# A change to a kernel

A Trainium2 kernel in raw Bass. Each change is traced through the code before it is run; then its result is given, and at the end why.

## The inputs

From the reference program:

~~~python
D_MODEL = 1024
BATCH = 1
SEQ = 1024
DEPTH = 1
D_MIX = D_MODEL
D_SGU = D_MIX // 2
SGU_GROUPS = 4
SGU_GROUP_DIM = D_SGU // SGU_GROUPS
CHUNK = 128
N_HEADS = 8
HEAD_DIM = (D_MIX - D_SGU) // N_HEADS
N_KV_HEADS = 2
GQA_GROUP = N_HEADS // N_KV_HEADS
ROT_DIM = HEAD_DIM // 4
ROPE_THETA = 500000.0
IDX_HEADS = 8
IDX_DIM = 64
TOPK_MAX = 256
Q_BLOCK = 128
D_FF = 4 * D_MODEL
EPS = 1e-6
COL_SIZES = (D_SGU, D_SGU,
             N_HEADS * HEAD_DIM,
             N_KV_HEADS * HEAD_DIM,
             N_KV_HEADS * HEAD_DIM,
             IDX_HEADS * IDX_DIM,
             IDX_DIM,
             IDX_HEADS)
D_IN = sum(COL_SIZES)
_first_inputs = first_inputs
_narrow_inputs = first_inputs
RWKV_WIDTH = D_MODEL // 2
RWKV_HEAD = 64
RWKV_HEADS = RWKV_WIDTH // RWKV_HEAD
DECAY_LORA = 64
AAA_LORA = 64
GATE_LORA = 128
LNX_EPS = 64e-5
DECAY_SCALE = math.exp(-0.5)
SSM_WIDTH = D_MODEL // 2
SSM_GROUP = 16
SSM_GROUPS = SSM_WIDTH // SSM_GROUP
SSM_STATE = 64
def setup_inputs(seed=0):
    out = dict(first_inputs(seed))
    for name, value in second_inputs(seed + 1).items():
        if name != "x":
            out[name + "_2"] = value
    return out
def setup_inputs(seed=0):
    import zlib
    import numpy as np
    out = dict(_drawn_inputs(seed))
    spreads = {}
    factors = {}
    for name, (base, spread) in spreads.items():
        noise = np.random.default_rng([zlib.crc32(name.encode()), seed]).standard_normal(out[name].shape)
        drawn = base * np.exp(spread * noise) if base else spread * noise
        out[name] = __import__('jax').numpy.asarray(drawn.astype(out[name].dtype))
    for name, factor in factors.items():
        out[name] = (out[name] * factor).astype(out[name].dtype)
    return out
~~~

## The kernel

This version passes the check below. Parts that the changes do not touch are left out, as marked.

~~~python
from contextlib import ExitStack
import numpy as np
import concourse.bass as bass
from concourse import mybir
P = 128
S = 1024
D = 1024
HALF = 512
KT = D // P
NT = S // P
D_SGU = 512
HEADS = 8
HD = 64
# ... lines 14 to 22 left out
RING = 4
EPS = 1e-6
LNX_EPS = 64e-5
DECAY_SCALE = float(np.exp(-0.5))
# ... lines 27 to 42 left out
    ("inv_freq", 1), ("eps", 1), ("lnx_eps", 1), ("minus_pi", 1),
]
COL_AT = {}
_n = 0
for _name, _k in COLS:
    COL_AT[_name] = (_n, _k)
# ... lines 49 to 55 stand in the diff
for _name, _k in CONSTS:
    CONST_AT[_name] = (_n, _k)
    _n += _k
N_CONSTS = _n
class Signal:
    def __init__(self, nc, ctx, name):
        self.sem = nc.alloc_semaphore(name) if ctx is None else ctx.enter_context(nc.semaphore(name))
# ... lines 63 to 67 left out
        self.sem, self.of, self.base, self.every = of.sem, of, base, every
    def at(self, count):
        return self.of.n + self.base + self.every * count
class Core:
    def __init__(self, nc, ctx, dram):
# ... lines 73 to 75 left out
        self.psum = ctx.enter_context(nc.psum_tensor("psum", [P, 8, HALF], F32))
        self.ring = self.sbuf(ctx, "weight_ring", [P, RING, KT * P])
# ... lines 78 to 82 left out
        self.slab_loaded = [self.flag(f"slab_loaded_{i}") for i in range(RING)]
        self.slab_used = self.flag("slab_used")
        self.slab_high = self.flag("slab_high")
        self.slab_split = self.flag("slab_split")
# ... lines 87 to 89 left out
        self.acc_free = self.flag("acc_free")
# ... lines 91 to 125 left out
    def stay_busy(self, pe, bank, times):
        for _ in range(times):
            pe.matmul(self.psum[:, bank, 0:P], self.const("ident"), self.const("ident"), start=True, stop=True)
# ... lines 129 to 135 left out
    def const(self, name):
        at, n = CONST_AT[name]
        return self.consts[:, at:at + n]
# ... lines 139 to 145 left out
    def wait(self, n=None):
# ... lines 147 to 150 left out
def split(dve, chain, x, high, low):
    sem, value = chain
    dve.tensor_copy(high, x).then_inc(sem, 1)
    dve.wait_ge(sem, value)
    return dve.tensor_tensor(out=low, in0=x, in1=high.bitcast(F32), op=ALU.subtract)
def round_tile(act, K, k, x, high):
    act.activation(high[:, k, :], x[:, k, :], ACT.Copy).then_inc(K.tile_high.sem, 1)
def rest_of_tile(dve, K, high0, k, x, high, low):
    dve.wait_ge(K.tile_high.sem, high0 + k + 1)
    dve.tensor_tensor(out=low[:, k, :], in0=x[:, k, :], in1=high[:, k, :].bitcast(F32), op=ALU.subtract) \
        .then_inc(K.tile_split.sem, 1)
def prefetch(sp, K, after, used0, total):
# ... lines 163 to 165 left out
    for last in range(total - RING, total):
        slot = last % RING
        sp.wait_ge(K.slab_used.sem, used0 + RING + last + 1)
        sp.dma_start(K.ring[:, slot, 0:cols], weights[slot]).then_inc(K.slab_loaded[slot].sem, 16)
def rms_norm(nc, K, ctx, src, tiles, out, gain, bias=None, add=None, size=None, eps="eps",
             side=None, store=None):
# ... lines 172 to 183 left out
                def _(sp):
                    if side:
                        sp.dma_start(side[0], side[1]).then_inc(K.load_done.sem, 16)
                        K.load_done.n += 16
                        sp.wait_ge(K.load_done.sem, K.load_done.n)
                    if store is not None:
                        for t in range(tiles):
                            sp.wait_ge(K.scaled.sem, scaled0 + t + 1)
                            sp.dma_start(store[:, t, :], out[:, t, :]).then_inc(K.store_done.sem, 16)
                        K.store_done.n += 16 * tiles
                        sp.wait_ge(K.store_done.sem, K.store_done.n)
            @block.scalar
            def _(act):
                for p in range(pairs):
                    if p >= 2:
                        act.wait_ge(K.sq_used.sem, used0 + p - 1)
                    act.activation(sq[:, p % 2, :], src[:, 2 * p, :], ACT.Square).then_inc(K.sq_ready.sem, 1)
                act.wait_ge(K.sq_used.sem, used0 + pairs)
                act.activation(root[:], K.psum[:, 4:6, :], ACT.Ln, scale=1.0 / size, bias=K.col(eps)) \
                    .then_inc(K.root_ready.sem, 1)
                act.wait_ge(K.root_ready.sem, root0 + 1)
                act.activation(root[:], root[:], ACT.Exp, scale=-0.5).then_inc(K.scale_ready.sem, 1)
                if bias is not None:
                    for t in range(tiles):
                        act.wait_ge(K.scaled.sem, scaled0 + t + 1)
                        ins = act.activation(out[:, t, :], out[:, t, :], ACT.Identity, bias=bias(t))
                        ins.then_inc(K.act_done.sem, 1)
            @block.tensor
            def _(pe):
                for p in range(pairs):
                    pe.wait_ge(K.pair_summed.sem, pair0 + p + 1)
                    for h in range(2):
                        mm = pe.matmul(K.psum[:, 4 + h, :], K.const("ones"),
                                       sq[:, p % 2, h * HALF:(h + 1) * HALF],
                                       start=(p == 0), stop=(p == pairs - 1))
                    mm.then_inc(K.sq_used.sem, 1)
# ... lines 220 to 240 left out
                def _(pool):
                    for t in range(1, tiles, 2):
                        pool.wait_ge(K.scaled.sem, scaled0 + t + 1)
                        pool.tensor_tensor(out=out[:, t, :], in0=src[:, t, :], in1=add[:, t, :], op=ALU.add)
# ... lines 245 to 255 left out
        def _(sp):
            for to, of in pairs:
                sp.dma_start(to, of).then_inc(K.load_done.sem, 16)
                K.load_done.n += 16
            sp.wait_ge(K.load_done.sem, K.load_done.n)
# ... lines 261 to 277 left out
def opening(nc, K, x, of, cos, sin, room, w_val):
    LATER = 2 * KT
    FIRST_BY_PE, ALTERNATE = KT + 1, 3
    psum = K.psum
    with ExitStack() as ctx:
# ... lines 283 to 291 left out
        used0, loaded0, load0 = K.slab_used.n + RING, [f.n for f in K.slab_loaded], K.load_done.n
        sq0, sq_used0, root0, dve0, act0, pe0 = (f.n for f in (K.sq_ready, K.sq_used, K.root_ready, K.dve_done,
                                                               K.act_done, K.pe_done))
        _, after = K.turn_of_ring()
# ... lines 296 to 303 left out
        def wait_slab(eng, s):
            eng.wait_ge(K.slab_loaded[s % RING].sem, loaded0[s % RING] + 16 * (s // RING + 1))
        with nc.Block() as block:
            @block.sync
            def _(sp):
# ... lines 309 to 314 left out
                for s in range(LATER):
                    if s >= RING:
                        wait_emptied(sp, s - RING)
                    sp.dma_start(K.ring[:, s % RING, :], K.dram["w_ada"][s]).then_inc(K.slab_loaded[s % RING].sem, 16)
                sp.dma_start(w_val, K.dram["w_val"]).then_inc(w_val_landed.sem, 16)
                weights, cols = after
                for slot in range(RING):
                    wait_emptied(sp, LATER - RING + slot)
                    sp.dma_start(K.ring[:, slot, 0:cols], weights[slot]).then_inc(K.slab_loaded[slot].sem, 16)
# ... lines 324 to 363 left out
            def _(dve):
                c = Chain(dve, K.dve_done)
                def add_slab(i):
# ... lines 367 to 369 left out
                    w = K.ring[:, s % RING, :]
# ... lines 371 to 380 left out
                c.step(dve.memset(quarter[:], float(np.pi / 2)))
# ... lines 382 to 385 left out
                reduce_angle(dve, c, sin[:], turns, angle, 0.0)
# ... lines 387 to 407 left out
            def _(act):
# ... lines 409 to 411 left out
                act.sem_inc(K.acc_free.sem, 2)
# ... lines 413 to 427 left out
                act.activation(cos[:], sin[:], ACT.Abs).then_inc(K.act_done.sem, 1)
                act.wait_ge(K.act_done.sem, act0 + 2)
                act.activation(cos[:], cos[:], ACT.Sin, scale=-1.0, bias=quarter[:]).then_inc(K.act_done.sem, 1)
                act.activation(sin[:], sin[:], ACT.Sin).then_inc(K.act_done.sem, 1)
                for h in range(2):
                    act.wait_ge(K.pe_done.sem, pe0 + 2 + h)
                    act.activation(row[:, h * HALF:(h + 1) * HALF], psum[0:1, 2 + h, :], ACT.Copy).then_inc(row_kept.sem, 1)
                for t in (1, 3, 5):
                    shifted(t)
        for f, many in ((landed[0], 16), (landed[1], 16), (K.load_done, 16), (K.slab_used, len(by_pe)), (K.sq_ready, KT),
                        (K.sq_used, KT), (K.pe_done, 4), (K.act_done, 4), (K.root_ready, 2), (row_kept, 2),
                        (w_val_landed, 16), (slab_added, len(by_dve))):
# ... lines 440 to 445 stand in the diff
    high, low = parts
    psum = K.psum
    used0, loaded0 = K.slab_used.n + RING, [f.n for f in K.slab_loaded]
    ahead, after = K.turn_of_ring()
    assert ahead
    with ExitStack() as ctx:
        w_high = K.sbuf(ctx, "weight_high", [P, 2, KT * P], F32R)
        w_low = K.sbuf(ctx, "weight_low", [P, 2, KT * P], F32R)
        turned = room[:, 0:2 * S].rearrange("p (a s) -> p a s", a=2)
        slots = [room[:, 2 * S:3 * S], room[:, 3 * S:4 * S], rot[:, N - 2, :], rot[:, N - 1, :]]
        landed = [K.shared_flag(f"landed_{n}") for n in range(4)]
        landed0 = [f.n for f in landed]
        mod_added, values_made, values_copied = K.shared_flag("mod_added"), K.pe_done, K.dve_done
        LATER = 4 * KT
        high0, split0, tile0, xhigh0, kept0 = K.slab_high.n, K.slab_split.n, K.tile_split.n, K.tile_high.n, K.acc_free.n + 2
        swapped, times_sin, times_cos, rotated = (
            K.flag(n).sem for n in ("rot_swapped", "rot_times_sin", "rot_times_cos", "rotated"))
        def two(bank):
            return psum[:, bank:bank + 2, :].rearrange("p b f -> p (b f)")
        def wait_used(eng, t):
            eng.wait_ge(K.slab_used.sem, used0 + t + 1)
        with nc.Block() as block:
            @block.sync
            def _(sp):
                def load(t):
                    sp.wait_ge(K.slab_split.sem, split0 + t - RING + 1)
                    sp.dma_start(K.ring[:, t % RING, :], weights[t]).then_inc(K.slab_loaded[t % RING].sem, 16)
                for q in range(4):
                    sp.dma_start(slots[q], K.dram["w_ada"][2 * KT + q]).then_inc(landed[q].sem, 16)
                load(RING)
                load(RING + 1)
                for t in range(N):
                    if t + 2 + RING < N:
                        load(t + 2 + RING)
                    for q in range(4 * t + 4, min(4 * t + 8, LATER)):
                        sp.wait_ge(mod_added.sem, mod_added.n + q - 3)
                        sp.dma_start(slots[q % 4], K.dram["w_ada"][2 * KT + q]).then_inc(landed[q % 4].sem, 16)
# ... lines 483 to 498 stand in the diff
                        pe.wait_ge(values_copied.sem, values_copied.n + n - 3)
                    for k in range(KT):
                        mm = pe.matmul(psum[:, 4 + n % 4, 0:136], x[:, k, n * P:(n + 1) * P], w_val[:, k, :],
                                       start=(k == 0), stop=(k == KT - 1))
                    mm.then_inc(values_made.sem, 1)
                for t in range(N):
                    pe.wait_ge(K.slab_split.sem, split0 + t + 1)
                    if t >= 2:
                        pe.wait_ge(K.acc_free.sem, kept0 + t - 1)
                    for k in range(KT):
                        if t == 0:
                            pe.wait_ge(K.tile_split.sem, tile0 + k + 1)
                        at = slice(k * P, (k + 1) * P)
                        for m, (w, v) in enumerate(((w_high, high), (w_high, low), (w_low, high))):
                            for h in range(2):
                                mm = pe.matmul(psum[:, 2 * (t % 2) + h, :], w[:, t % 2, at],
# ... lines 515 to 548 stand in the diff
                        .then_inc(rotated, 1)
                def copy_values(n):
                    dve.wait_ge(values_made.sem, values_made.n + n + 1)
                    dve.tensor_copy(val[:, n, :], psum[:, 4 + n % 4, 0:P])
                    dve.tensor_scalar(w_idx[:, n, :], psum[:, 4 + n % 4, P:P + HEADS], HEADS ** -0.5, None,
                                      op0=ALU.mult).then_inc(values_copied.sem, 1)
                def add_mod(q):
# ... lines 556 to 580 left out
    K.slab_high.n += N
    K.slab_split.n += N
    K.acc_free.n += N
    K.tile_high.n += KT
    for f, many in ((mod_added, LATER), (values_made, NT), (values_copied, NT)) + tuple((f, 16 * LATER // 4) for f in landed):
# ... lines 586 to 594 left out
def index_scores(nc, K, rot, w_idx, score, bits):
    QI, KI, BANKS, RELUS = 5, 9, 4, 3
    steps = [(b, h) for b in SCORED for h in range(HEADS)]
    with ExitStack() as ctx:
# ... lines 599 to 601 left out
        psum = K.psum
# ... lines 603 to 606 left out
        with nc.Block() as block:
            @block.tensor
            def _(pe):
                for i, (b, h) in enumerate(steps):
                    if i >= BANKS:
                        pe.wait_ge(relu_done, i - BANKS + 1)
                    rows, n = slice((h % 2) * HD, (h % 2 + 1) * HD), (b + 1) * P
                    for lo in range(0, n, HALF):
                        w = min(HALF, n - lo)
                        mm = pe.matmul(psum[:, 2 * (i % BANKS) + lo // HALF, 0:w],
                                       rot[rows, QI + h // 2, b * P:(b + 1) * P], rot[rows, KI, lo:lo + w],
                                       start=True, stop=True)
                    mm.then_inc(scores_ready, 1)
            @block.scalar
            def _(act):
                for i, (b, h) in enumerate(steps):
                    act.wait_ge(scores_ready, i + 1)
                    if i >= RELUS:
                        act.wait_ge(score_added, i - RELUS + 1)
                    n = (b + 1) * P
                    act.activation(relu[:, i % RELUS, 0:n], keys(2 * (i % BANKS), n), ACT.Relu, scale=HD ** -0.5) \
                        .then_inc(relu_done, 1)
            @block.vector
            def _(dve):
                for i, (b, h) in enumerate(steps):
                    n = (b + 1) * P
                    s, w = score[:, score_at(b):score_at(b) + n], w_idx[:, b, h:h + 1]
                    dve.wait_ge(relu_done, i + 1)
                    if h == 0:
                        ins = dve.tensor_scalar(s, relu[:, i % RELUS, 0:n], w, None, op0=ALU.mult)
                    else:
                        dve.wait_ge(score_added, i)
                        ins = dve.scalar_tensor_tensor(out=s, in0=relu[:, i % RELUS, 0:n], scalar=w, in1=s,
                                                       op0=ALU.mult, op1=ALU.add)
                    ins.then_inc(score_added, 1)
            @block.gpsimd
            def _(pool):
                for bit in range(31):
                    pool.memset(bits[:, 0, bit:bit + 1], (2 << bit) - 1)
                    pool.memset(bits[:, 1, bit:bit + 1], 1 << bit)
                pool.memset(score[:, 0:score_at(2)], 0.0).then_inc(causal_done, 1)
                pool.wait_ge(causal_done, 1)
                for b in (0, 1):
                    own = score[:, score_at(b) + b * P:score_at(b + 1)]
                    pool.affine_select(out=own, in_=own, pattern=[[-1, P]], compare_op=ALU.is_ge, fill=AWAY,
                                       base=0, channel_multiplier=1).then_inc(causal_done, 1)
                for a, b in enumerate(SCORED):
                    pool.wait_ge(score_added, HEADS * (a + 1))
                    own = score[:, score_at(b) + b * P:score_at(b + 1)]
                    pool.affine_select(out=own, in_=own, pattern=[[-1, P]], compare_op=ALU.is_ge, fill=FAR,
                                       base=0, channel_multiplier=1).then_inc(causal_done, 1)
GATED_SQUARES, GATED_SUM = (5, 6, 9), 0
def select_and_gate(nc, K, parts, merged, score, bits, rot, found):
# ... lines 660 to 668 left out
    ahead, after = K.turn_of_ring()
    assert ahead
    with ExitStack() as ctx:
# ... lines 672 to 676 left out
        w_high = K.sbuf(ctx, "weight_high", [P, 2, KT * P], F32R)
        w_low = K.sbuf(ctx, "weight_low", [P, 2, KT * P], F32R)
# ... lines 679 to 695 left out
        used0, loaded0, load0 = K.slab_used.n, [f.n for f in K.slab_loaded], K.load_done.n
# ... lines 697 to 705 left out
        with nc.Block() as block:
            @block.sync
            def _(sp):
                sp.dma_start(w[:], K.dram["w_spatial"]).then_inc(K.load_done.sem, 16)
                sp.dma_start(bias[:], K.dram["b_spatial"].broadcast_to([P, 4, P])).then_inc(K.load_done.sem, 16)
                for s in range(RING, slabs):
                    sp.wait_ge(K.slab_used.sem, used0 + s + 1)
                    sp.dma_start(K.ring[:, s % RING, :], K.dram["w_u"][s - RING]) \
                        .then_inc(K.slab_loaded[s % RING].sem, 16)
                prefetch(sp, K, after, used0, slabs)
            @block.tensor
            def _(pe):
                def tokens(n, k, first, last):
                    slot, cols, at = k // 2, slice(k % 2 * D_SGU, (k % 2 + 1) * D_SGU), slice(n * P, (n + 1) * P)
                    if n == 0:
                        if k < 4:
                            pe.wait_ge(slab_split, slot + 1)
                        else:
                            pe.wait_ge(K.slab_loaded[slot].sem, loaded0[slot] + 16)
# ... lines 725 to 741 left out
                def gate(t):
                    pe.wait_ge(K.slab_loaded[t].sem, loaded0[t] + 32)
# ... lines 744 to 748 left out
                    pe.wait_ge(slab_split, 2 + t + 1)
# ... lines 750 to 756 left out
                def mix(g):
                    if g == 0:
                        pe.wait_ge(mask_made, 4)
                        pe.wait_ge(normed, NT)
# ... lines 761 to 798 left out
            def _(act):
# ... lines 800 to 818 left out
                def round_slab(slot):
                    act.wait_ge(K.slab_loaded[slot].sem, loaded0[slot] + 16)
                    act.activation(w_high[:, slot, :], K.ring[:, slot, :], ACT.Copy).then_inc(slab_rounded, 1)
                def round_half(t):
                    act.wait_ge(K.slab_used.sem, used0 + RING + 2)
                    act.wait_ge(K.slab_loaded[t].sem, loaded0[t] + 32)
                    act.activation(half_of(t, w_high), K.ring[:, t, 0:HALF], ACT.Copy).then_inc(slab_rounded, 1)
# ... lines 826 to 854 left out
            def _(pool):
# ... lines 856 to 865 left out
                def rest_of_slab(slot):
                    pool.wait_ge(slab_rounded, slot + 1)
                    pool.tensor_tensor(out=w_low[:, slot, :], in0=K.ring[:, slot, :], in1=w_high[:, slot, :].bitcast(F32),
                                       op=ALU.subtract).then_inc(slab_split, 1)
                def rest_of_half(t):
                    pool.wait_ge(slab_rounded, 2 + t + 1)
                    pool.tensor_tensor(out=half_of(t, w_low), in0=K.ring[:, t, 0:HALF], in1=half_of(t, w_high).bitcast(F32),
                                       op=ALU.subtract).then_inc(slab_split, 1)
# ... lines 874 to 1038 left out
def attend(nc, K, rot, val, never, found, out, gated):
# ... lines 1040 to 1058 left out
    with ExitStack() as ctx:
# ... lines 1060 to 1063 left out
        turned = K.sbuf(ctx, "p_turned_sbuf", [P, 2, NT, 2, 4, P])
# ... lines 1065 to 1077 left out
        psum = K.psum
# ... lines 1079 to 1113 left out
        with nc.Block() as block:
# ... lines 1115 to 1222 left out
            def _(act):
# ... lines 1224 to 1232 left out
                def evict(a):
                    act.wait_ge(pv_ready, a + 1)
                    act.activation(y_t[:, a % 2, :], psum[:, VALUES + a % 2, :], ACT.Copy).then_inc(y_evicted, 1)
# ... lines 1236 to 1345 left out
def mix_and_ffn(nc, K, x_twin, room_twin, hid_twin, weights, x_from, w_up, w_down, gain, bias, first, x_dram, kept, out=None):
# ... lines 1347 to 1349 left out
    ahead, after = K.turn_of_ring()
# ... lines 1351 to 1353 left out
    psum = K.psum
    ones = K.const("ones")
    used0, loaded0 = K.slab_used.n + RING, [f.n for f in K.slab_loaded]
# ... lines 1357 to 1369 left out
        for _ in range(many):
# ... lines 1371 to 1386 left out
    for n, (what, _) in enumerate(steps):
# ... lines 1388 to 1391 left out
    with ExitStack() as ctx:
# ... lines 1393 to 1475 left out
        def wait_used(eng, n):
            if n < MIX:
                eng.wait_ge(K.slab_used.sem, used0 + n + 1)
            elif n == MIX:
                wait_product(eng, "p1", 0)
            else:
                wait_product(eng, "p2", n - MIX - 1)
# ... lines 1483 to 1501 left out
        def w_high(n):
            return parts_operand[:, (n % 2) * KT * P:(n % 2 + 1) * KT * P]
        def w_low(n):
# ... lines 1505 to 1510 left out
        with nc.Block() as block:
# ... lines 1512 to 1821 left out
            def _(act):
# ... lines 1823 to 1840 left out
                def round_w(n):
                    act.wait_ge(K.slab_loaded[n % RING].sem, landed(n))
                    wait(act, w_split, 2)
                    wait_used(act, n - 2)
                    act.activation(w_high(n), K.ring[:, n % RING, :], ACT.Copy).then_inc(w_rounded.sem, 1)
# ... lines 1846 to 2550 left out
def shift_and_features(nc, K, normed, h, parts, parts_dram, decay_dram, gate_dram, mag, s5_dram):
# ... lines 2552 to 2554 left out
    N = SHIFT_TILES + GATE_TILES
    psum = K.psum
    used0, loaded0 = K.slab_used.n + RING, [f.n for f in K.slab_loaded]
    high0, split0, tile0, xhigh0 = K.slab_high.n, K.slab_split.n, K.tile_split.n, K.tile_high.n
# ... lines 2559 to 2561 left out
    ahead, after = K.turn_of_ring()
# ... lines 2563 to 2580 left out
    with ExitStack() as ctx:
        def buf(name, shape):
            return K.sbuf(ctx, name, list(shape))
        w_high = K.sbuf(ctx, "weight_high", [P, 2, KT * P], F32R)
        w_low = K.sbuf(ctx, "weight_low", [P, 2, KT * P], F32R)
# ... lines 2586 to 2593 left out
        dt, are, small, em, theta, turns, cos, sin, half, t0, t1, nr, ar, ai, rden, cr, ci = (
# ... lines 2595 to 2641 left out
        def wait_used(eng, n):
            eng.wait_ge(K.slab_used.sem, used0 + n + 1)
# ... lines 2644 to 2680 left out
                    done(("before", j, g), dve.tensor_tensor(out=tmp[:, g, :], in0=run[:, g, :], in1=rate[:, g, :],
                                                             op=ALU.subtract))
# ... lines 2683 to 3116 left out
                    act.wait_ge(dve_sem, dve_at["before", j, g])
# ... lines 3118 to 3191 left out
def rwkv_chunks(nc, K, parts_dram, con, decay, y, bonus, gate, room, more_room, u_tokens, u_dram):
    H, LEVELS = HEADS, 4
    TURNS = 4
    with ExitStack() as ctx:
# ... lines 3196 to 3240 left out
        psum = K.psum
# ... lines 3242 to 3253 left out
        def bank_heads(bank, n=HD):
# ... lines 3255 to 3261 left out
        with nc.Block() as block:
            @block.sync
            def _(sp):
                sp.dma_start(parts[:, 0, 0:BETA_END], parts_dram[0, :, 0:BETA_END]).then_inc(loaded_even, 16)
                sp.dma_start(parts[:, 0, BETA_END:], parts_dram[0, :, BETA_END:]).then_inc(first_ends.sem, 16)
                for n in range(1, NT):
                    if n >= 2:
                        sp.wait_ge(rho_made, n - 1)
                    sp.dma_start(parts[:, n % 2], parts_dram[n]).then_inc(loaded[n % 2], 16)
                    if n == 1:
                        sp.dma_start(u_dram, u_tokens).then_inc(K.store_done.sem, 16)
                sp.wait_ge(K.store_done.sem, K.store_done.n + 16)
                for odd in range(2):
                    sp.wait_ge(loaded[odd], 16 * (NT // 2))
# ... lines 3276 to 3633 left out
                dve.scalar_tensor_tensor(out=centre[:], in0=K.const("head_ones"), scalar=-1.0 / HD,
                                         in1=K.const("ident"), op0=ALU.mult, op1=ALU.add).then_inc(centre_made, 1)
# ... lines 3636 to 3773 left out
            def _(pool):
                ident = K.const("ident")
# ... lines 3776 to 3818 left out
def u2_tokens(nc, K, parts, room, con, decay, decay_dram):
    high, low = parts
    used0, loaded0 = K.slab_used.n, [f.n for f in K.slab_loaded]
    ahead, after = K.turn_of_ring()
    assert ahead and WT == RING
    with ExitStack() as ctx:
        K.sbuf(ctx, "gates_under_way", [P, 2 * S - 18 * CH])
        w_high = K.sbuf(ctx, "u_weight_high", [P, WT, KT * P], F32R)
        K.sbuf(ctx, "table_under_way", [P, 7, S])
        w_low = K.sbuf(ctx, "u_weight_low", [P, WT, KT * P], F32R)
# ... lines 3829 to 3832 left out
        high0, split0, ready0, copied0 = K.slab_high.n, K.slab_split.n, K.pe_done.n, K.act_done.n
        with nc.Block() as block:
            @block.sync
            def _(sp):
                masks = K.dram["r_consts"][:, 0:N_R - S].rearrange("p (k t) -> p k t", t=P)
                chunk_decay = decay_dram.rearrange("k (j o) c -> o k j c", o=2)
                for f in gates_stored:
                    sp.wait_ge(f.sem, f.n)
                for half, rows in enumerate((slice(0, HD), slice(HD, P))):
                    for at, to in ((0, 2 - 2 * half), (2, 2 * half), (4, 4)):
                        many = 2 if at < 4 else N_MASKS - 4
                        sp.dma_start(con[rows, to:to + many], masks[rows, at:at + many, half * CH:(half + 1) * CH]) \
                            .then_inc(K.load_done.sem, 16)
                    sp.dma_start(decay[rows], chunk_decay[half]).then_inc(K.load_done.sem, 16)
                prefetch(sp, K, after, used0, WT)
                sp.wait_ge(table_stored.sem, table_stored.n + 16)
                sp.wait_ge(K.load_done.sem, load0 + 128)
            @block.vector
            def _(dve):
                for n in range(WT):
                    dve.wait_ge(K.slab_loaded[n].sem, loaded0[n] + 16)
                for k in range(KT):
                    at = slice(k * P, (k + 1) * P)
                    x = K.ring[:, :, at]
                    dve.tensor_copy(w_high[:, :, at], x).then_inc(K.slab_high.sem, 1)
                    dve.wait_ge(K.slab_high.sem, high0 + k + 1)
                    dve.tensor_tensor(out=w_low[:, :, at], in0=x, in1=w_high[:, :, at].bitcast(F32),
                                      op=ALU.subtract).then_inc(K.slab_split.sem, 1)
                dve.wait_ge(K.slab_split.sem, split0 + KT)
                dve.sem_inc(K.slab_used.sem, WT)
            @block.tensor
            def _(pe):
                K.stay_busy(pe, 7, 4)
                for k in range(KT):
                    pe.wait_ge(K.slab_split.sem, split0 + k + 1)
                    at = slice(k * P, (k + 1) * P)
                    for m in range(BLOCK):
                        j = BLOCK - 1 - m
                        for i, (x, w) in enumerate(((high, w_high), (high, w_low), (low, w_high))):
                            mm = pe.matmul(K.psum[:, m, :], x[:, k, j:S:BLOCK], w[:, :, at],
                                           start=(k == 0 and i == 0), stop=(k == KT - 1 and i == 2))
                        if k == KT - 1:
                            mm.then_inc(K.pe_done.sem, 1)
            @block.scalar
            def _(act):
                for m in range(BLOCK):
                    act.wait_ge(K.pe_done.sem, ready0 + m + 1)
                    act.activation(stage[:, :, m, :], K.psum[:, m, :].rearrange("p (n c) -> p n c", c=16), ACT.Copy) \
                        .then_inc(K.act_done.sem, 1)
# ... lines 3882 to 3890 left out
def rwkv_output(nc, K, out, y, parts, g_a, gate_dram, s5, s5_dram, u_dram):
    N, B = KT, BLOCK
    _, table, q, win_t, toeplitz = s5
# ... lines 3894 to 3896 left out
    psum = K.psum
    used0, loaded0 = K.slab_used.n + RING, [f.n for f in K.slab_loaded]
    high0, split0, tile0, xhigh0 = K.slab_high.n, K.slab_split.n, K.tile_split.n, K.tile_high.n
    free0, gated0, load0, pool0 = K.acc_free.n + 2, K.posted.n + 2, K.load_done.n, K.pool_done.n
    ahead, after = K.turn_of_ring()
    assert ahead
    LOADS = 2 + 2 * B
    with ExitStack() as ctx:
        w_high = K.sbuf(ctx, "weight_high", [P, 2, WT * P], F32R)
        w_low = K.sbuf(ctx, "weight_low", [P, 2, WT * P], F32R)
# ... lines 3907 to 3910 left out
        def wait_used(eng, n):
            eng.wait_ge(K.slab_used.sem, used0 + n + 1)
        with nc.Block() as block:
            @block.sync
            def _(sp):
# ... lines 3916 to 3918 left out
                for n in range(RING, N):
                    sp.wait_ge(K.slab_split.sem, split0 + n - RING + 1)
                    sp.dma_start(K.ring[:, n % RING, 0:WT * P], weights[n]).then_inc(K.slab_loaded[n % RING].sem, 16)
# ... lines 3922 to 3935 left out
            def _(pool):
                pool.wait_ge(K.tile_split.sem, tile0 + WT)
                pool.wait_ge(K.slab_split.sem, split0 + 2)
                pool.memset(toeplitz, 0.0).then_inc(K.pool_done.sem, 1)
            @block.tensor
            def _(pe):
                K.stay_busy(pe, 7, 4)
                for n in range(N):
                    pe.wait_ge(K.slab_split.sem, split0 + n + 1)
                    if n >= 2:
                        pe.wait_ge(K.acc_free.sem, free0 + n - 1)
# ... lines 3947 to 3957 left out
            def _(act):
                for k in range(WT):
                    round_tile(act, K, k, y, high)
                for n in range(N):
                    wait_used(act, n)
                    act.activation(out[:, n, :], banks(n).rearrange("p b f -> p (b f)"), ACT.Copy) \
                        .then_inc(K.acc_free.sem, 1)
            @block.vector
            def _(dve):
                def split_w(n):
                    dve.wait_ge(K.slab_loaded[n % RING].sem, loaded0[n % RING] + 16 * (n // RING + 1))
                    if n >= 2:
                        wait_used(dve, n - 2)
                    split(dve, (K.slab_high.sem, high0 + n + 1), K.ring[:, n % RING, 0:WT * P], w_high[:, n % 2, :],
                          w_low[:, n % 2, :]).then_inc(K.slab_split.sem, 1)
# ... lines 3973 to 3976 left out
                for n in range(N):
# ... lines 3978 to 3980 left out
                    dve.wait_ge(K.acc_free.sem, free0 + n + 1)
# ... lines 3982 to 3989 left out
def ssm_blocks(nc, K, s5, u, y):
    mag, table, q, win_t, toeplitz = s5
    N, B, QUADS = SSM_TILES, BLOCK, SSM_TILES // 4
    psum = K.psum
    with ExitStack() as ctx:
# ... lines 3995 to 4007 left out
        with nc.Block() as block:
            @block.vector
            def _(dve):
# ... lines 4011 to 4013 left out
                for four in range(QUADS):
# ... lines 4015 to 4029 left out
                    for o in range(2):
                        c.wait(at["turned", four] + 1 + o)
# ... lines 4032 to 4049 left out
            def _(pe):
# ... lines 4051 to 4059 left out
                def state_inputs(four):
                    pe.wait_ge(u_copied, 2 * four + 2)
                    if four >= 2:
                        pe.wait_ge(K.dve_done.sem, at["turned", four - 2])
# ... lines 4064 to 4148 left out
def combine(nc, K, ya, yb, ys, gate, gate_dram):
    N, ACCS, width = 2 * KT, 3, WT * P
    LAST = N - 1
    used0, accfree0, post0 = K.slab_used.n, K.acc_free.n + 2, K.posted.n + 2
    high0, split0, xhigh0, tile0 = K.slab_high.n, K.slab_split.n, K.tile_high.n, K.tile_split.n
    loaded0 = [f.n for f in K.slab_loaded]
    landed = [K.shared_flag(f"landed_{n}") for n in range(4)]
    landed0 = [f.n for f in landed]
    psum = K.psum
    weights = [K.dram["w_glu"][n // 2 + KT * (n % 2)] for n in range(N)]
    ahead, after = K.turn_of_ring()
# ... lines 4160 to 4164 left out
    with ExitStack() as ctx:
        stage = K.sbuf(ctx, "sigmoid", [P, 2, S])
        w_high = K.sbuf(ctx, "weight_high", [P, 2, width], F32R)
        w_low = K.sbuf(ctx, "weight_low", [P, 2, width], F32R)
# ... lines 4169 to 4173 left out
        with nc.Block() as block:
            @block.sync
            def _(sp):
                def load_gate(q):
                    sp.dma_start(gate[:, 2 * q:2 * q + 2, :], gate_dram[:, 2 * q:2 * q + 2, :]).then_inc(landed[q].sem, 16)
                load_gate(0)
                for n in range(RING, N):
                    if n % 2 == 0 and n < RING + 6:
                        load_gate((n - RING) // 2 + 1)
                    sp.wait_ge(K.slab_split.sem, split0 + n - RING + 1)
                    sp.dma_start(K.ring[:, n % RING, 0:width], weights[n]).then_inc(K.slab_loaded[n % RING].sem, 16)
                prefetch(sp, K, after, used0, N)
            @block.tensor
            def _(pe):
# ... lines 4188 to 4190 left out
                def slab(n):
                    if n >= ACCS:
                        pe.wait_ge(K.acc_free.sem, accfree0 + n - ACCS + 1)
                    pe.wait_ge(K.slab_split.sem, split0 + n + 1)
# ... lines 4195 to 4199 left out
                def first_slab():
                    for k in range(WT):
                        pe.wait_ge(K.tile_high.sem, xhigh0 + k + 1)
                        if k == 0:
                            pe.wait_ge(K.slab_high.sem, high0 + 1)
                        for h in range(2):
                            product(0, h, k, w_high, high, k == 0, False)
                        if k == 0:
                            pe.wait_ge(K.slab_split.sem, split0 + 1)
# ... lines 4209 to 4214 left out
                def last_slab():
                    pe.wait_ge(K.acc_free.sem, accfree0 + LAST - ACCS + 1)
                    pe.wait_ge(K.slab_split.sem, split0 + N)
# ... lines 4218 to 4229 left out
            def _(act):
                for k in range(WT):
                    round_tile(act, K, k, ys, high)
                for n in range(LAST):
                    t = n // 2
                    act.wait_ge(K.slab_used.sem, used0 + RING + n + 1)
                    if n % 2 == 0:
                        act.activation(halves(yb[:, t, :]), acc(n), ACT.Identity, bias=bias(t, 0)).then_inc(K.acc_free.sem, 1)
                    else:
                        if t >= 2:
                            act.wait_ge(K.posted.sem, post0 + t - 1)
                        act.activation(halves(stage[:, t % 2, :]), acc(n), ACT.Sigmoid, bias=bias(t, 1)) \
                            .then_inc(K.acc_free.sem, 1)
# ... lines 4243 to 4246 left out
                act.activation(stage[:, 1, HALF:S], acc(LAST)[:, 1, :], ACT.Sigmoid, bias=bias(KT - 1, 1)) \
                    .then_inc(K.acc_free.sem, 1)
            @block.vector
            def _(dve):
                def split_slab(n):
                    dve.wait_ge(K.slab_loaded[n % RING].sem, loaded0[n % RING] + 16 * (n // RING + 1))
                    if n >= 2:
                        dve.wait_ge(K.slab_used.sem, used0 + RING + n - 1)
                    split(dve, (K.slab_high.sem, high0 + n + 1), K.ring[:, n % RING, 0:width], w_high[:, n % 2, :],
                          w_low[:, n % 2, :]).then_inc(K.slab_split.sem, 1)
                def gate_value(t):
                    dve.wait_ge(landed[t // 2].sem, landed0[t // 2] + 16)
                    dve.wait_ge(K.acc_free.sem, accfree0 + 2 * t + 1)
# ... lines 4260 to 4270 left out
                for n in range(LAST):
# ... lines 4272 to 4275 left out
                    else:
                        dve.wait_ge(K.acc_free.sem, accfree0 + n + 1)
# ... lines 4278 to 4280 left out
                dve.wait_ge(K.acc_free.sem, accfree0 + N)
# ... lines 4282 to 4287 left out
def build(nc, dram):
    with ExitStack() as ctx:
        K = Core(nc, ctx, dram)
        full, narrow = KT * P, WT * P
        K.ring_order = [
            (dram["w_ada"], full), (dram["w_rot"], full), (dram["w_v"], full),
            (dram["w_out"], full), ([dram["w_shift"][t] for t in SHIFT_ORDER], full), (dram["w_u2"], full),
            (dram["w_rwkv_proj"], narrow), ([dram["w_glu"][n // 2 + KT * (n % 2)] for n in range(2 * KT)], narrow),
            (dram["w_out2"], full),
        ]
        K.passing = []
        x_t = dram["x"].rearrange("(t p) s -> p t s", p=P)
        merged, merged_operand = K.twin(ctx, "merged", [P, KT, S])
        with ExitStack() as proj:
            rot = K.sbuf(proj, "q_k_qi_ki", [P, 10, S])
# ... lines 4303 to 4307 left out
            with ExitStack() as inner:
                parts = K.pair(inner, "h", [P, KT, S])
                with ExitStack() as angles:
                    cos = K.sbuf(angles, "cos", [P, S])
                    sin = K.sbuf(angles, "sin", [P, S])
# ... lines 4313 to 4317 left out
            attend(nc, K, rot, val, score, found, merged[:, 4:8, :], merged[:, 0:4, :])
# ... lines 4319 to 4329 left out
        parts_dram = nc.dram_tensor("rwkv_parts", (NT, P, N_PARTS, WT, P), F32).ap()
# ... lines 4331 to 4370 left out
def slabs(w, kt):
    k, n = w.shape
    return np.ascontiguousarray(
# ... lines 4374 to 4377 left out
def columns(v):
    return np.asarray(v, np.float32).reshape(-1, P).T
def paired(w):
    return w.reshape(w.shape[:-1] + (2, 4, HD)).swapaxes(-3, -2).reshape(w.shape)
def shape_constants():
    a = np.zeros((P, N_CONSTS), np.float32)
    i = np.arange(P)
    def put(name, m):
        at, n = CONST_AT[name]
        a[:, at:at + n] = m
# ... lines 4388 to 4400 stand in the diff
    w_in, q0 = x["w_in"][0], 2 * D_SGU
    wq, wk = w_in[:, q0:q0 + 512], w_in[:, q0 + 512:q0 + 640]
    wval, wqi = w_in[:, q0 + 640:q0 + 768], w_in[:, q0 + 768:q0 + 1280]
    wki, wwi = w_in[:, q0 + 1280:q0 + 1344], w_in[:, q0 + 1344:q0 + 1352]
    w_rot = np.concatenate([paired(wq), wk, wqi, wki, wki], axis=1)
    inv = np.zeros(P, np.float32)
# ... lines 4407 to 4413 stand in the diff
        "g_pre_ffn": x["g_pre_ffn"], "g_post_ffn": x["g_post_ffn"], "norm1_g": x["norm1_g_2"],
        "mu": x["mu_shift_2"], "k_k": x["k_k_2"], "k_a": x["k_a_2"], "r_k": x["r_k_2"], "w0": x["w0_2"],
        "a0": x["a0_2"], "lnx_w": x["lnx_w_2"], "lnx_b": x["lnx_b_2"], "d_skip": x["d_skip_2"],
        "b_glu": x["b_glu_2"], "norm2_g": x["norm2_g_2"], "norm_f_g": x["norm_f_g_2"],
        "a_re": x["a_re_2"], "a_im": x["a_im_2"], "log_dt": np.repeat(x["log_dt_2"], HD, axis=-1),
        "inv_freq": inv, "eps": np.full(P, EPS), "lnx_eps": np.full(P, LNX_EPS), "minus_pi": np.zeros(P),
    }
    cols = np.concatenate([columns(vec[name]) for name, _ in COLS], axis=1)
    def by_token(w):
        return np.ascontiguousarray(w.reshape(KT, P, -1).transpose(1, 0, 2))
    out = {
        "cols": cols, "consts": shape_constants(), "x": np.ascontiguousarray(x["x"][0].T),
        "positions": x["positions"], "w_ada": x["w_ada"][0].reshape(KT, P, 6, D).transpose(2, 0, 1, 3).reshape(6 * KT, P, D), "w_u": slabs(w_in[:, 0:512], KT),
        "w_rot": slabs(w_rot, KT), "w_v": k_slabs(w_in[:, 512:1024], D_SGU),
        "w_val": by_token(np.concatenate([wval, wwi], axis=1)),
        "w_spatial": np.ascontiguousarray(x["w_spatial"][0].transpose(2, 0, 1)),
        "b_spatial": x["b_spatial"],
        "w_out": slabs(np.concatenate([x["w_out"][0][:512], paired(x["w_out"][0][512:].T).T]), KT),
# ... lines 4432 to 4434 left out
    return {k: np.ascontiguousarray(v) for k, v in out.items()}
def rwkv_constants():
    a = np.zeros((P, N_R), np.float32)
    r, c = np.arange(P)[:, None], np.arange(P)[None, :]
    same = r // CH == c // CH
    def put(name, m, i=0):
        at = R_AT[name][0] + i * m.shape[1]
        a[:, at:at + m.shape[1]] = m
    put("transposed", np.concatenate([-1.0 * (same & (r < c)), same & (r <= c), same & (r < c),
                                      same & (r <= c)], axis=1))
    put("minus_lower", -1.0 * (same & (r > c)))
    for i in range(6):
        n = 1 << i
        block = (r // (2 * n) == c // (2 * n)) & (r // n == c // n + 1)
        put("lower", block, i)
        put("upper", block.T, i)
    put("no_reset", np.broadcast_to(np.arange(S)[None, :] % CH != 0, (P, S)))
    return a
def state_rows(b):
    out = np.zeros((SSM_TILES, 2, HD, 2, 16), b.dtype)
# ... lines 4455 to 4457 left out
def lay_out_2(x):
    w_in = x["w_in_2"][0]
    up = np.zeros((P, 2, W2), np.float32)
    up[:, 0] = np.concatenate([x["w_decay_up_2"][0], x["w_aaa_up_2"][0]])
# ... lines 4462 to 4472 left out
def kernel(**inputs):
    import concourse.bacc as bacc
    from concourse.bass_utils import run_bass_kernel_spmd
    arrays = {f"in_{k}": v for k, v in lay_out({k: np.asarray(v) for k, v in inputs.items()}).items()}
# ... lines 4477 to 4484 left out
~~~

## The check

Each version is built for the chip and then run in the instruction-level simulator with its race detector on. The run must end, and the outputs must be finite and agree with the reference within bounds. A version can fail by a data race, a semaphore race, a deadlock, NaN or inf, wrong values, a read of memory that it has not written, or a refusal by the build. The simulator fills memory that was never written with NaN and refuses most reads of bytes that still belong to an earlier tile.

## Change 1, to the kernel above

~~~diff
--- before.py
+++ after.py
@@ -49,7 +49,7 @@
     _n += _k
 N_COLS = _n
 CONSTS = [
-    ("ident", 128), ("ones", 128), ("head_ones", 128), ("rope_swap", 128), ("t_ge_s", 128),
+    ("ident", 128), ("ones", 128), ("head_ones", 128), ("t_ge_s", 128),
 ]
 CONST_AT = {}
 _n = 0
@@ -440,6 +440,7 @@
             f.n += many
         for f in K.slab_loaded:
             f.n += 16 * LATER // RING
+PARTNER = [i + 8 if i < 8 else i - 8 if i < 16 else i for i in range(32)]
 def rotated_product(nc, K, x, parts, rot, cos, sin, room, val, w_idx, w_val):
     N = 10
     weights = K.dram["w_rot"]
@@ -483,16 +484,6 @@
                 prefetch(sp, K, after, K.slab_used.n, N)
             @block.tensor
             def _(pe):
-                def swap(t):
-                    pe.wait_ge(K.acc_free.sem, kept0 + t + 1)
-                    if t >= 2:
-                        pe.wait_ge(times_sin, t - 1)
-                    else:
-                        pe.wait_ge(values_copied.sem, values_copied.n + NT)
-                    for h in range(2):
-                        mm = pe.matmul(psum[:, 4 + 2 * (t % 2) + h, :], K.const("rope_swap"),
-                                       rot[:, t, h * HALF:(h + 1) * HALF], start=True, stop=True)
-                    mm.then_inc(swapped, 1)
                 pe.wait_ge(K.shared_flag("w_val_landed").sem, K.shared_flag("w_val_landed").n)
                 for n in range(NT):
                     if n >= 4:
@@ -515,34 +506,48 @@
                                                v[:, k, h * HALF:(h + 1) * HALF], start=(k == 0 and m == 0),
                                                stop=(k == KT - 1 and m == 2))
                     mm.then_inc(K.slab_used.sem, 1)
-                    if t:
-                        swap(t - 1)
-                swap(N - 1)
-                K.stay_busy(pe, 0, 24)
+                pe.wait_ge(values_copied.sem, values_copied.n + NT)
+                K.stay_busy(pe, 4, 24)
             @block.scalar
             def _(act):
+                def round_w(t):
+                    act.wait_ge(K.slab_loaded[t % RING].sem, loaded0[t % RING] + 16 * (t // RING + 1))
+                    act.activation(w_high[:, t % 2, :], K.ring[:, t % RING, :], ACT.Copy).then_inc(K.slab_high.sem, 1)
+                round_w(0)
                 for k in range(KT):
                     round_tile(act, K, k, x, high)
+                round_w(1)
                 for t in range(N):
                     wait_used(act, t)
                     if t == N - 2:
                         act.wait_ge(mod_added.sem, mod_added.n + LATER)
                     act.activation(rot[:, t, :], two(2 * (t % 2)), ACT.Copy).then_inc(K.acc_free.sem, 1)
+                    if t + 2 < N:
+                        round_w(t + 2)
+            @block.gpsimd
+            def _(pool):
+                for t in range(N - 1):
+                    pool.wait_ge(swapped, t + 1)
+                    pool.tensor_tensor(out=rot[:, t, :], in0=rot[:, t, :], in1=cos[:], op=ALU.mult).then_inc(times_cos, 1)
             @block.vector
             def _(dve):
                 def split_w(t):
-                    dve.wait_ge(K.slab_loaded[t % RING].sem, loaded0[t % RING] + 16 * (t // RING + 1))
+                    dve.wait_ge(K.slab_high.sem, high0 + t + 1)
                     if t >= 2:
                         wait_used(dve, t - 2)
-                    split(dve, (K.slab_high.sem, high0 + t + 1), K.ring[:, t % RING, :], w_high[:, t % 2, :], w_low[:, t % 2, :]) \
-                        .then_inc(K.slab_split.sem, 1)
+                    dve.tensor_tensor(out=w_low[:, t % 2, :], in0=K.ring[:, t % RING, :],
+                                      in1=w_high[:, t % 2, :].bitcast(F32), op=ALU.subtract).then_inc(K.slab_split.sem, 1)
                 def rotate(t):
-                    dve.wait_ge(swapped, t + 1)
+                    dve.wait_ge(K.acc_free.sem, kept0 + t + 1)
                     if t >= 2:
                         dve.wait_ge(rotated, t - 1)
-                    dve.tensor_tensor(out=turned[:, t % 2, :], in0=two(4 + 2 * (t % 2)), in1=sin[:], op=ALU.mult) \
+                    dve.stream_shuffle(turned[:, t % 2, :], rot[:, t, :], PARTNER).then_inc(swapped, 1)
+                    dve.wait_ge(swapped, t + 1)
+                    dve.tensor_tensor(out=turned[:, t % 2, :], in0=turned[:, t % 2, :], in1=sin[:], op=ALU.mult) \
                         .then_inc(times_sin, 1)
-                    dve.tensor_tensor(out=rot[:, t, :], in0=rot[:, t, :], in1=cos[:], op=ALU.mult).then_inc(times_cos, 1)
+                    if t == N - 1:
+                        dve.wait_ge(times_cos, t)
+                        dve.tensor_tensor(out=rot[:, t, :], in0=rot[:, t, :], in1=cos[:], op=ALU.mult).then_inc(times_cos, 1)
                     dve.wait_ge(times_sin, t + 1)
                     dve.wait_ge(times_cos, t + 1)
                     dve.tensor_tensor(out=rot[:, t, :], in0=rot[:, t, :], in1=turned[:, t % 2, :], op=ALU.add) \
@@ -4388,13 +4393,6 @@
     put("ident", np.eye(P))
     put("ones", np.ones((P, P)))
     put("head_ones", i[:, None] // HD == i[None, :] // HD)
-    swap = np.zeros((P, P))
-    for m in range(P):
-        if m % HD < 8:
-            swap[m + 8, m] = -1.0
-        elif m % HD < 16:
-            swap[m - 8, m] = 1.0
-    put("rope_swap", swap)
     put("t_ge_s", i[None, :] >= i[:, None])
     return a
 def lay_out(x):
@@ -4407,7 +4405,7 @@
     freq = (500000.0 ** (-np.arange(0, 16, 2, dtype=np.float64) / 16)).astype(np.float32)
     for p in range(P):
         if p % HD < 16:
-            inv[p] = freq[p % 8]
+            inv[p] = freq[p % 8] * (-1 if p % HD < 8 else 1)
     vec = {
         "c": x["c"], "b_ada": x["b_ada"], "g_pre_mix": x["g_pre_mix"], "g_sgu_v": x["g_sgu_v"],
         "g_out_sgu": x["g_out_sgu"], "g_out_attn": paired(x["g_out_attn"]), "g_post_mix": x["g_post_mix"],
~~~

### Trace

1. Hunks, in order.
- CONSTS loses `rope_swap` (128 columns).
- `PARTNER`, a 32-entry list, is added.
- PE loses `swap(t)`, which wrote banks 4-7, waited on `acc_free`, `times_sin` and `values_copied`, and raised `swapped`. It gains a wait on `values_copied` and `stay_busy` moves from bank 0 to bank 4.
- ACT gains `round_w(t)` (reads `K.ring`, writes `w_high[t%2]`, raises `slab_high`).
- Pool gains the cosine products for t=0..8 (`rot`, `cos`, `times_cos`).
- DVE: `split_w` makes only `w_low`. `rotate` shuffles `rot` into `turned`, multiplies it in place by `sin`, and multiplies by `cos` itself only for t=9.
- Host: the swap matrix is gone and `inv` is negative for `p % HD < 8`.

2. Arithmetic of the rotation. The old matrix gave out[m] = -x[m+8] for m%64 < 8, x[m-8] for 8..15, and 0 above. `PARTNER` gives i+8 for i<8 and i-8 for 8..15, otherwise i. It is its own inverse, so the reading direction of the mask does not matter. The minus sign moves to the sine: `freq[p % 8] * (-1 if p % HD < 8 else 1)` gives sin(-a) = -sin(a) on the first eight rows. Rows 8..15 keep +sin(a). Both match.

3. Does the shuffle disturb rows it should not? The pattern repeats every 32 partitions, so rows 32..47 of each 64-row head are swapped too, and rows 16..31 and 48..63 hold themselves. For all of these `if p % HD < 16` is false, so `inv` stays 0, the angle is 0 and the sine is 0. The product is a finite x times 0, where formerly it was 0 times 0. The sum is then rot * cos(0), as before.

4. Does the cosine survive a negative angle? The printed lines are `act.activation(cos[:], sin[:], ACT.Abs)` and then `Sin, scale=-1.0, bias=quarter`, that is sin(pi/2 - |angle|), which is even. The body of `reduce_angle` is left out. The Abs form implies a signed reduced angle, so a reduction to nearest would serve both signs. How it rounds negative turns cannot be read here, so this stays a residual risk.

5. Rounding on ACT, first trips. `round_w(0)` waits `loaded0[0] + 16`, the count DVE used before, and writes `w_high[:, 0]`. DVE `split_w(0)` waits `high0 + 1`, reads the ring and `w_high`, and writes `w_low`. PE waits `split0 + 1`. So PE's read of `w_high` follows ACT's write through DVE's wait. `round_w(1)` comes after eight `round_tile` calls, none of which waits on DVE. `split_w(1)` therefore cannot block ACT.

6. Middle trip, t=5. ACT runs `round_w(5)` after evicting slab 3, whose `wait_used(act, 3)` requires slab_used `used0+4`. PE has then finished with `w_high[:, 1]` and `w_low[:, 1]` of slab 3. DVE's read of `w_high` for slab 3 preceded `slab_split` 4, which PE waited for. `round_w(5)` waits slot 1 at `loaded0+32`. Last trip: `round_w(9)` runs after evict 7 and waits slot 1 at `loaded0+48`. The slabs through slot 1 are 1, 5, 9, so three loads match.

7. Could a DMA overwrite a ring slot while ACT reads it? `load(t)` waits `split0 + t - RING + 1`. That split waited for `slab_high`, raised by ACT's completed read of the same slab. For t=8 the wait is `split0+5`, so slab 4 has been rounded and subtracted. `prefetch` waits on PE's use of slabs 6..9, later still. DVE lost its own `slab_loaded` wait but inherits it through `slab_high`. No slot count can be met by a later DMA, since each later DMA follows the earlier slab's split. That closes it.

8. Does ACT's longer order make a cycle? At t=8 ACT waits `mod_added` for 32. Slabs 8 and 9 were rounded after evictions 6 and 7, ahead of that wait, so PE and DVE can proceed on them. `split_w(t)` now also needs eviction t-2, with t-2 at most 7, and those evictions wait only for PE. The DVE driving order is left out, but any order that met the old waits meets these: the old `rotate(t)` needed `swapped`, which needed `acc_free` at `kept0+t+1`, exactly the new first wait. The old one needed further PE progress besides.

9. `rotate(0)`: DVE waits `acc_free` at `kept0+1`, shuffles `rot[:, 0]` to `turned[:, 0]`, and raises `swapped` to 1. It waits for 1 before the in-place product, which settles the same-engine read after write that the Trainium skill's Vector page warns about. Pool waits `swapped` 1, so its in-place write of `rot[:, 0]` follows the shuffle's read, and ACT's write of `rot` reaches it through the same chain. The sum waits `times_sin` 1 and `times_cos` 1. Pool never touches `turned`.

10. `rotate(5)`: `dve.wait_ge(rotated, 4)` means sum 3 has finished reading `turned[:, 1]`. Pool's sixth product raises `times_cos` to 6, which is what the sum waits for.

11. `rotate(9)`: two engines raise `times_cos`. Can the count be ambiguous? Pool raises it nine times (t=0..8). DVE waits `times_cos >= 9` before its own product, then waits for 10. Every earlier wait is at most 9 and only Pool can meet it. The DVE product also follows the shuffle, because DVE waited `swapped` 10. Closed.

12. Borrowed memory. `slots` uses `rot[:, 8]`, `rot[:, 9]` and room beyond 2S, while `turned` is room 0..2S. ACT's `mod_added` wait at t=8 precedes both evictions into the borrowed `rot` tiles, and the shuffles of tiles 8 and 9 follow those evictions. Disjoint or ordered.

13. PSUM. Removing `swap` drops its wait on `values_copied`, which guarded banks 4-7. Slab products use only banks 0-3, guarded by `acc_free` at `kept0 + t - 1`. The last evictions of banks 0-3 can still run during `stay_busy`, but that now writes bank 4, and `pe.wait_ge(values_copied.sem, values_copied.n + NT)` puts it after all eight value copies. The old bank 0 would have met eviction 8; the move avoids it. No printed reader of banks 4-7 remains, though 556-580 are left out.

14. Legality. The Pool product has three SBUF operands, so the no-PSUM rule holds. The shuffle is fp32 SBUF to SBUF, both operands from partition 0, with separate output. The Trainium skill's Vector page describes the reshape block's SHUFFLE as a 32-way permute, matching the list length. `ACT.Copy` into an F32R tile is the form `round_tile` already uses. DVE's two-input instructions all start at partition 0, so quadrants agree. A Pool section already in the left-out lines cannot be excluded or assumed.

15. Constants. Host and device layouts both derive from `CONSTS`, and the matching `put` is removed with the entry. No printed reader of `rope_swap` remains. `slab_high` and `slab_split` are advanced by N as before: `slab_high` has ten raises by ACT and `slab_split` ten by DVE.

16. Forecast: no fault follows from the printed lines. The riskiest new access is Pool's in-place write of `rot[:, t]` beside the shuffle of the same tile, closed by `pool.wait_ge(swapped, t + 1)`. Next is `w_high` rewritten by ACT, closed by `wait_used(act, t)` before `round_w(t + 2)`. What remains is the unseen handling of negative angles in `reduce_angle`, which would show as wrong values. A pass is expected.

Verdict before the run: it passes the check (chance of passing: 85 in 100).

### Result

The version passed the check.

## Why change 1 passed

A near version failed with a data race:

~~~text
PsumBankConflict: PSUM bank conflict (core 0): DVE READ(psum) and the earlier Activation READ(psum) both use PSUM bank 0, partitions 0-31, and nothing orders them: the earlier instruction is Activation instruction #47 and engine DVE is only synchronized with Activation instructions through #46.
Prior Instruction I-1061 : ACT Activation wait:S[mod_added]>=32 out=[dt.float32@q_k_qi_ki_set+8192:[[10240, 128], [1, 1024]]] in=[dt.float32@psum_set:[[4096, 128], [1, 1024]], 0, 1, 0] func=ActivationFunctionType.Copy  update:S[acc_free]++1
[cut]
~~~

From that version to this one:

~~~diff
--- before.py
+++ after.py
@@ -497,5 +497,4 @@
                     if t >= 2:
                         pe.wait_ge(K.acc_free.sem, kept0 + t - 1)
-                        pe.wait_ge(swapped, t - 1)
                     for k in range(KT):
                         if t == 0:
@@ -508,6 +507,6 @@
                                                stop=(k == KT - 1 and m == 2))
                     mm.then_inc(K.slab_used.sem, 1)
-                pe.wait_ge(swapped, N - 1)
-                K.stay_busy(pe, 0, 24)
+                pe.wait_ge(values_copied.sem, values_copied.n + NT)
+                K.stay_busy(pe, 4, 24)
             @block.scalar
             def _(act):
@@ -529,5 +528,5 @@
             def _(pool):
                 for t in range(N - 1):
-                    pool.wait_ge(K.acc_free.sem, kept0 + t + 1)
+                    pool.wait_ge(swapped, t + 1)
                     pool.tensor_tensor(out=rot[:, t, :], in0=rot[:, t, :], in1=cos[:], op=ALU.mult).then_inc(times_cos, 1)
             @block.vector
@@ -540,13 +539,12 @@
                                       in1=w_high[:, t % 2, :].bitcast(F32), op=ALU.subtract).then_inc(K.slab_split.sem, 1)
                 def rotate(t):
-                    wait_used(dve, t)
+                    dve.wait_ge(K.acc_free.sem, kept0 + t + 1)
                     if t >= 2:
                         dve.wait_ge(rotated, t - 1)
-                    dve.stream_shuffle(turned[:, t % 2, :], two(2 * (t % 2)), PARTNER).then_inc(swapped, 1)
+                    dve.stream_shuffle(turned[:, t % 2, :], rot[:, t, :], PARTNER).then_inc(swapped, 1)
                     dve.wait_ge(swapped, t + 1)
                     dve.tensor_tensor(out=turned[:, t % 2, :], in0=turned[:, t % 2, :], in1=sin[:], op=ALU.mult) \
                         .then_inc(times_sin, 1)
                     if t == N - 1:
-                        dve.wait_ge(K.acc_free.sem, kept0 + t + 1)
                         dve.wait_ge(times_cos, t)
                         dve.tensor_tensor(out=rot[:, t, :], in0=rot[:, t, :], in1=cos[:], op=ALU.mult).then_inc(times_cos, 1)
~~~

The easiest place to break is `rotate(t)`. The new shuffle replaces a PE product, and its source decides which waits are needed. This version reads SBUF: `dve.wait_ge(K.acc_free.sem, kept0 + t + 1)` comes first, then `dve.stream_shuffle(turned[:, t % 2, :], rot[:, t, :], PARTNER)`. ACT alone evicts banks 0-3, and DVE sees the finished copy. Pool's in-place product is held by `pool.wait_ge(swapped, t + 1)`.

The near version used `wait_used(dve, t)` and shuffled from `two(2 * (t % 2))`. PE's completion released both DVE and ACT onto the same banks. The message names ACT's copy at offset 8192 = 8 x 1024 with `mod_added` >= 32, so tile 8, bank 0. The DVE partner is likely shuffle 8.

Tiles 0 to 7 were probably ordered by accident: `round_w(t + 2)` follows eviction t on ACT, and `split_w(t + 2)` waits for it. `if t + 2 < N` ends that at tile 8. The DVE call order is left out, so this is likely only.

The rule is in the message and the Trainium skill's PSUM page: two engines, reads included, may not be on one bank and quadrant at once. The old kernel was protected because only ACT read banks 0-3 here, while DVE read the swapped product from banks 4-7.

On a chip. No chip run of this version is shown, and a pass in the simulator leaves that open.

The trace in hindsight. The forecast was right. Step 9 decided it: `acc_free`, then the shuffle, then Pool's product. Step 13 supports it: banks 0-3 stay with ACT, and PE's last product waited only for evictions 0 to 7, so `stay_busy` on bank 0 could have met eviction 8 (not run alone).

Step 8 is false in "those evictions wait only for PE". On ACT's in-order queue, eviction 7 sits behind `round_w(8)`, which waits slot 0 at `loaded0[0] + 48`, hence on SP's load and DVE's splits.

Steps 4, 8 and 13 touched left-out lines. The pass settles in the simulator the negative angles, the DVE order, and unseen readers of banks 4-7.

To carry over. When a PSUM consumer moves to another engine, check that it waits for the other reader of that bank and not just for the producing matmul. Test the last tiles separately, where a look-ahead step that ordered the earlier ones no longer runs.
